# A change to a kernel

A Trainium2 kernel in raw Bass. Each change is traced through the code before it is run; then its result is given, and at the end why.

## The inputs

From the reference program:

~~~python
D_MODEL = 1024
BATCH = 1
SEQ = 128
DEPTH = 2
DEC_BATCH = 1
DEC_SEQ = 512
PAST_LEN = 128
GRID_W = 64
MIX_W = D_MODEL
N_GROUPS = 4
GW = MIX_W // N_GROUPS
CONV_K = 31
GLA_HEADS = 4
GLA_DK = GW // GLA_HEADS
GLA_DV = GW // GLA_HEADS
GLA_LR = 16
GLA_TAU = 16.0
GDN_HEADS = 4
GDN_DK = GW // GDN_HEADS
GDN_DV = GW // GDN_HEADS
GDN_CONV_K = 3
SC_K = 3
CHUNK = 64
D_FF = 2816
N_EXPERTS = 8
TOP_K = 2
D_FF_EXPERT = 1408
N_DENSE = (DEPTH + 1) // 2
N_MOE = DEPTH // 2
ALPHA = (2 * DEPTH) ** 0.25
BETA_INIT = (8 * DEPTH) ** -0.25
EPS = 1e-5
IN_SIZES = (GW, GW,
            GW, GW, GW, GW,
            2 * GLA_LR,
            GW, GW, GW, GW,
            GDN_HEADS,
            2 * GDN_HEADS,
            GW, GW, GW)
N_IN = 13 * GW + 2 * GLA_LR + 3 * GDN_HEADS
kernel_name = "hybrid_bidir_diffusion_trunk_step"
~~~

The reference program's inputs, by name, type and shape:

~~~text
x_prompt: float32 [1, 128, 1024]
x_sample: float32 [1, 512, 1024]
c: float32 [1, 1024]
state_gla: float32 [1, 2, 2, 4, 64, 64]
state_gdn: float32 [1, 2, 2, 4, 64, 64]
c_ctx: float32 [1024]
w_ada: float32 [2, 1024, 6144]
b_ada: float32 [2, 6144]
w_in: float32 [2, 1024, 3372]
w_out: float32 [2, 1024, 1024]
conv_w: float32 [2, 31, 256]
conv_b: float32 [2, 256]
conv_ln_g: float32 [2, 256]
conv_ln_b: float32 [2, 256]
conv_pw: float32 [2, 256, 256]
gla_w_lr: float32 [2, 2, 16, 256]
gla_b_lr: float32 [2, 2, 256]
gla_norm_g: float32 [2, 256]
gdn_conv_w: float32 [2, 3, 768]
gdn_a_log: float32 [2, 2, 4]
gdn_dt_bias: float32 [2, 2, 4]
gdn_norm_g: float32 [2, 256]
sc_conv_w: float32 [2, 3, 256]
ln1_g: float32 [2, 1024]
ln1_b: float32 [2, 1024]
ln2_g: float32 [2, 1024]
ln2_b: float32 [2, 1024]
ffn_w_gate: float32 [1, 1024, 2816]
ffn_w_up: float32 [1, 1024, 2816]
ffn_w_down: float32 [1, 2816, 1024]
moe_router: float32 [1, 1024, 8]
moe_w_gate: float32 [1, 8, 1024, 1408]
moe_w_up: float32 [1, 8, 1024, 1408]
moe_w_down: float32 [1, 8, 1408, 1024]
~~~

## The kernel

This version passes the check below. Parts that the changes do not touch are left out, as marked.

~~~python
from contextlib import ExitStack
import concourse.bass as bass
from concourse import mybir
F32 = mybir.dt.float32
BF16 = mybir.dt.bfloat16
F32R = mybir.dt.float32r
I32 = mybir.dt.int32
U32 = mybir.dt.uint32
ALU = mybir.AluOpType
ACT = mybir.ActivationFunctionType
AX = mybir.AxisListType
P = 128
class Signal:
    def __init__(self, sem):
        self.sem = sem
        self.n = 0
        self.base = 0
    def up(self, k=1):
        self.n += k
        return k
    def at(self, value):
        return self.base + value
def trunk_kernel(nc, a, out):
    DEPTH, D, N_IN = a["w_in"].shape
    CTX = a["x_prompt"].shape[1]
    LAT = a["x_sample"].shape[1]
    T = CTX + LAT
    TT = T // P
    KD = D // P
    GRID_W = 64
    ROWS = LAT // GRID_W
# ... lines 32 to 34 left out
    DK = a["state_gla"].shape[4]
    LR = a["gla_w_lr"].shape[2]
    GLA_TAU = 16.0
    CHUNK = 64
    NCH = T // CHUNK
    NE = a["moe_w_gate"].shape[1]
    FE = a["moe_w_gate"].shape[3]
    FT = FE // P
    DENSE = a["ffn_w_gate"].shape[2] // FE
    ALPHA = (2 * DEPTH) ** 0.25
    EPS = 1e-5
    QSCALE = DK ** -0.5
    SEQS = ((0, CTX), (CTX, T))
    SHORT = ((0, 512), (512, T))
    assert D == 1024 and J == 2 and H == 4 and DK == 64 and CTX == P and T == 640 and FE == 11 * P
    UW = T + 4
    names = ["aval", "agate", "gq", "gk", "gv", "gg", "lr", "dq", "dk", "dv", "dgate", "bd", "sb", "sc", "sx"]
    widths = {n: GW for n in names} | {"lr": 2 * LR, "bd": 3 * H}
    in_tiles, slot, col = [], {}, 0
# ... lines 54 to 61 left out
    U = len(in_tiles)
# ... lines 63 to 73 left out
        at, o = {}, 0
# ... lines 75 to 83 left out
    PER_EXPERT = 2 * FT + KD
    assert PER_EXPERT % RING == 0
    ctx = ExitStack()
    with ctx:
        def sb(name, shape, dt=F32):
            return ctx.enter_context(nc.sbuf_tensor(name, shape, dt))
        signals = {}
        def sem(name, l=None):
            if l is None or name not in signals:
                signals[name] = Signal(ctx.enter_context(nc.semaphore(name)))
            signals[name].base = signals[name].n
            return signals[name]
# ... lines 96 to 98 left out
        x_sum = sb("x_sum", [P, T])
        mod = sb("mod", [P, 6 * KD, 2])
# ... lines 101 to 103 left out
        ident = sb("ident", [P, P])
# ... lines 105 to 119 left out
        psum = ctx.enter_context(nc.psum_tensor("psum", [P, 4, 1024], F32))
        def bank(n):
            return psum[:, n // 2, (n % 2) * 512:(n % 2) * 512 + 512]
        ctx.enter_context(nc.allow_non_contiguous_dma(reason="small loads"))
        PADC = CONV_K // 2
# ... lines 125 to 135 stand in the diff
            mix = lower.enter_context(nc.sbuf_tensor(f"mix_{tag}", [P, KD, T], F32))
            x_rows = [h[:].rearrange("p k t -> p (k t)")[:, t * D:(t + 1) * D] for t in range(TT)]
# ... lines 138 to 160 stand in the diff
        ring_used = sem("ring_used")
# ... lines 162 to 167 left out
        for l in range(DEPTH):
            blocks = [(a["w_ada"][l], m * P, P, KD) for m in range(6 * KD)]
            parts["ada", l] = (sum(map(len, stream)), len(blocks))
            stream.append(blocks)
            blocks = [(a["w_in"][l], c, n, KD) for _, _, c, n in in_tiles]
            parts["in", l] = (sum(map(len, stream)), len(blocks))
            stream.append(blocks)
            blocks = [(a["w_out"][l], m * P, P, KD) for m in range(KD)]
# ... lines 176 to 197 left out
        def load_block(eng, n):
# ... lines 199 to 201 left out
            if flat[n] is None:
# ... lines 203 to 205 left out
                dst = ring_view(s, k)
            else:
                w, c, m, k = flat[n]
                src, dst = column_block(w, c, m), ring_view(s, k, m)
            eng.dma_start(dst, src).then_inc(ring_loaded[s].sem, 16)
        def load_ahead(eng, part, turn=0, queues=1):
            base, count = parts[part]
            for n in range(base + RING, base + count + RING):
                if n < len(flat) and n % queues == turn:
                    load_block(eng, n)
# ... lines 216 to 221 stand in the diff
                ins.then_inc(consts.sem, consts.up())
# ... lines 223 to 277 left out
                def _(sp):
                    sp.dma_start(x_rows[0], a["x_prompt"][0]).then_inc(x_in.sem, x_in.up(16))
                    sp.dma_start(h[:].rearrange("p k t -> p (k t)")[:, D:TT * D].rearrange("p (t f) -> p t f", f=D),
                                 a["x_sample"][0].rearrange("(t p) f -> p t f", p=P)).then_inc(x_in.sem, x_in.up(16))
                    for n in range(RING):
                        load_block(sp, n)
# ... lines 284 to 297 left out
                def _(act):
                    for l in range(0, DEPTH, 2):
                        for dst, src in parameter_rows(l):
                            act.dma_start(dst, src).then_inc(stage_in.sem, stage_in.up(16))
# ... lines 302 to 323 left out
                def _(act):
                    for s, n in ((0, "c_ctx"), (1, "c")):
                        nc.scalar.activation(cond[:, :, s], pb[:, 0, at_b[n]:at_b[n] + KD], ACT.Silu)
# ... lines 327 to 420 left out
                def _(dve):
                    for k in range(0, KD, 2):
                        for s, (t0, t1) in enumerate(SEQS):
                            nc.vector.tensor_scalar(h[:, k, t0:t1], x[:, k, t0:t1], mod[:, (c + 1) * KD + k, s:s + 1],
                                                    mod[:, c * KD + k, s:s + 1], ALU.mult, ALU.add)
                @block.scalar
                def _(act):
                    for k in range(1, KD, 2):
                        for s, (t0, t1) in enumerate(SEQS):
                            nc.scalar.activation(h[:, k, t0:t1], x[:, k, t0:t1], ACT.Identity,
                                                 scale=mod[:, (c + 1) * KD + k, s:s + 1],
                                                 bias=mod[:, c * KD + k, s:s + 1])
# ... lines 433 to 485 left out
                def _(sp):
                    load_ahead(sp, ("in", l))
# ... lines 488 to 688 left out
                    def turn(i):
                        if i >= 2:
                            pe.wait_ge(copied[i % 2].sem, copied[i % 2].at(i // 2))
                        for t in range(TT):
                            ins = nc.tensor.transpose(psum[:, 2 + i % 2, t * P:(t + 1) * P],
                                                      jobs[i][0][:, t * P:(t + 1) * P], ident[:])
                        ins.then_inc(turned.sem, turned.up())
# ... lines 696 to 875 left out
                def _(act):
                    for t in range(TT):
                        act.wait_ge(outs.sem, outs.at(t + 1))
                        dst = u[:, slot["gv"]:slot["gv"] + J, t * P:(t + 1) * P]
                        nc.scalar.activation(dst, bank(6 + t % 2)[:, 0:J * P].rearrange("p (j c) -> p j c", j=J),
                                                     ACT.Copy).then_inc(kept.sem, kept.up())
# ... lines 882 to 902 left out
                def _(pe):
                    for j in range(J):
                        pe.wait_ge(scalar_done.sem, scalar_done.at(j + 1))
                        for c0, c1 in SHORT:
                            ins = nc.tensor.matmul(psum[:, j, c0:c1], head_sum[:], tmp[:, j, c0:c1], start=True, stop=True)
                        ins.then_inc(tensor_done.sem, tensor_done.up())
# ... lines 909 to 1174 left out
                                    ins = nc.tensor.matmul(b2[:, hd * P:(hd + 1) * P], B["X"][:, hd, :], B["TiT"][:, hd, :],
                                                           start=True, stop=True)
# ... lines 1177 to 1205 left out
                                ins = nc.tensor.matmul(b2[r0:r0 + DK, j * DK:(j + 1) * DK], B["KD"][:, hd, :],
                                                       B["VN"][:, hd, :], start=True, stop=True)
# ... lines 1208 to 1229 left out
                            nc.scalar.activation(B["D"], B["D"], ACT.Exp).then_inc(scalar_done.sem, scalar_done.up())
# ... lines 1231 to 1265 left out
                            nc.gpsimd.tensor_tensor(B["D"], B["D"], until[:, s:s + 1, :].to_broadcast([P, H, P]), ALU.mult)\
# ... lines 1267 to 1296 left out
                            nc.vector.tensor_tensor(B["D"], v3(4 * s), gz, ALU.subtract)\
# ... lines 1298 to 1300 left out
                            nc.vector.tensor_scalar(B["D"], B["D"], 0.0, None, ALU.min)\
# ... lines 1302 to 1332 left out
                            nc.vector.tensor_tensor(B["KD"], k_tok[:, t, :].rearrange("p (h e) -> p h e", h=H), bt, ALU.mult)\
# ... lines 1334 to 1452 left out
        HALF = T // 2
# ... lines 1454 to 1457 left out
        def split_products(pair, w_high, w_low, k_tiles, high, low, before=None):
# ... lines 1459 to 1468 left out
        def project_out(l):
# ... lines 1470 to 1475 left out
            with ExitStack() as own:
                def tensor(name, shape):
                    return own.enter_context(nc.sbuf_tensor(f"out_{name}_{l}", shape, F32R))
                mh, ml = tensor("mix_high", [P, KD, T]), tensor("mix_low", [P, KD, T])
                wh, wl = tensor("weights_high", [P, 2, KD * P]), tensor("weights_low", [P, 2, KD * P])
                with nc.Block() as block:
                    @block.sync
                    def _(sp):
                        load_ahead(sp, ("out", l))
# ... lines 1485 to 1513 left out
                    def _(dve):
# ... lines 1515 to 1525 left out
                        for m in range(KD):
# ... lines 1527 to 1535 left out
                            ins.then_inc(added.sem, added.up())
                    @block.gpsimd
                    def _(pool):
                        for m in range(1, KD):
                            pool.wait_ge(added.sem, added.at(m + 1))
                            if m > 1:
                                pool.wait_ge(summed.sem, summed.at(m - 1))
# ... lines 1543 to 1548 stand in the diff
            logits = area[:, 0:TT * NE].rearrange("p (t n) -> p t n", t=TT)
# ... lines 1550 to 1552 left out
            share = area[:, 160:170].rearrange("p (i t) -> p i t", i=2)
            comb = area[:, 200:240].rearrange("p (t n) -> p t n", t=TT)
            part = area[:, 240:280].rearrange("p (t n) -> p t n", t=TT)
            numbers = area[:, 280:320].rearrange("p (t n) -> p t n", t=TT)
# ... lines 1557 to 1581 stand in the diff
                        for k in range(KD):
                            ins = nc.tensor.matmul(psum[:, 0, t * NE:(t + 1) * NE], h[:, k, t * P:(t + 1) * P],
# ... lines 1584 to 1598 left out
                    for s in range(TT):
                        nc.tensor.matmul(psum[:, 0, TT * NE:(TT + 1) * NE], ones.to_broadcast([P, P]),
                                         chosen[:, s, :], start=(s == 0), stop=(s == TT - 1))
                    nc.tensor.matmul(psum[:, 0, 512:512 + P], ones.to_broadcast([P, P]), until[:, 0, :],
# ... lines 1603 to 1618 stand in the diff
                        ins.then_inc(inner.sem, inner.up())
                        dve.wait_ge(inner.sem, inner.n)
# ... lines 1621 to 1630 left out
                    nc.vector.tensor_tensor(chosen, comb, part, ALU.add).then_inc(chosen_ready.sem, chosen_ready.up())
                    nc.vector.tensor_tensor(share[:, 1, :], top[:, :, 1], top[:, :, 0], ALU.subtract)\
                        .then_inc(lead.sem, lead.up())
                    dve.wait_ge(lead_exp.sem, lead_exp.at(1))
# ... lines 1635 to 1651 stand in the diff
                        step(nc.vector.tensor_scalar(slot_number[:, t:t + 1], psum[:, 0, 512 + P:512 + P + 1],
                                                     float(t * P), None, ALU.add))
                    full = counting.rearrange("p (b c) -> p b c", c=STEP)[:, 0:NS - 1, STEP - 1]
                    step(nc.vector.tensor_tensor(over, total.unsqueeze(2).to_broadcast([P, NE, NS - 1]),
# ... lines 1656 to 1662 stand in the diff
                        act.wait_ge(turned.sem, turned.at(t + 1))
                        nc.scalar.activation(h_rows[:, t, :], psum[:, 1 + t % 3, :], ACT.Copy)\
# ... lines 1665 to 1675 stand in the diff
            slot_taken = sem("ffn_slot_taken", l)
            high_done, low_done = sem("ffn_weights_high", l), sem("ffn_weights_low", l)
            modulated, m_high, m_low = (sem(f"ffn_{n}", l) for n in ("modulated", "trunk_high", "trunk_low"))
            x_scaled = sem("ffn_x_scaled", l)
            gates, hid, hid_high, hid_low = (sem(f"ffn_{n}", l) for n in ("gates", "hidden", "hidden_high", "hidden_low"))
            added = sem("ffn_added", l)
            summed = sem("ffn_summed", l)
            upper.close()
            lower.close()
            with ExitStack() as own:
                def tensor(name, shape, dt):
                    return own.enter_context(nc.sbuf_tensor(f"ffn_{name}_{l}", shape, dt))
# ... lines 1688 to 1696 left out
                with nc.Block() as block:
# ... lines 1698 to 1816 left out
                    def _(pool):
# ... lines 1818 to 1821 left out
                        with pool.Fori(0, turns) as e:
                            for m in range(1, KD):
                                pool.wait_ge(added.sem, e * KD + (added.base + m + 1))
                                if m > 1:
                                    pool.wait_ge(summed.sem, e * (KD - 1) + (summed.base + m - 1))
                                nc.gpsimd.tensor_tensor(x_sum[:], x[:, 0, :] if m == 1 else x_sum[:], x[:, m, :], ALU.add)\
                                    .then_inc(summed.sem, 1)
                            pool.wait_ge(summed.sem, e * (KD - 1) + (summed.base + KD - 1))
            place_lower(f"after_{l}")
# ... lines 1831 to 1857 stand in the diff
                    if i + RING < PER_EXPERT or not last:
                        src, k = expert_block(l, e + (i + RING) // PER_EXPERT, (i + RING) % PER_EXPERT)
                        eng.dma_start(ring_view(n % RING, k), src).then_inc(ring_loaded[n % RING].sem, 16)
# ... lines 1861 to 1901 stand in the diff
                            ins.then_inc(ring_used.sem, 1)
                        for m in range(KD):
                            n = base + 2 * FT + m
                            pe.wait_ge(ring_loaded[n % RING].sem, (e * (PER_EXPERT // RING) + (n // RING + 1)) * 16)
                            if m == 0:
                                pe.wait_ge(gates.sem, e * FT + FT)
                            if m >= 4:
                                pe.wait_ge(outputs_in[m % 2].sem, e * HALF + ((m - 4) // 2 + 1))
                            w = ring_view(n % RING, FT)
                            for k in range(FT):
                                if m == 0:
                                    pe.wait_ge(hid.sem, e * FT + (k + 1))
                                for c0, c1 in pieces(width):
# ... lines 1915 to 1941 stand in the diff
                            turn_or_wider(widths, 1 if widths[0] < NARROW_WIDTHS else len(widths) // 2)
                        def turn_or_wider(widths, cut):
# ... lines 1944 to 1947 left out
                                narrow_first(widths[:cut])
# ... lines 1949 to 1962 stand in the diff
                            if f >= 2:
# ... lines 1964 to 2008 stand in the diff
                            nc.vector.tensor_tensor(hidden[f], tmp[:, f % 2, :], psum[:, (2 * f + 1) % 4, 0:T],
                                                    ALU.mult).then_inc(hid.sem, 1)
# ... lines 2011 to 2041 stand in the diff
            with nc.Block() as block:
                @block.tensor
                def _(pe):
                    for t in range(TT):
                        if t >= 4:
                            pe.wait_ge(copied.sem, copied.at(t - 3))
                        for k in range(KD):
                            ins = nc.tensor.transpose(psum[:, t % 4, k * P:(k + 1) * P], x[:, k, t * P:(t + 1) * P], ident[:])
                        ins.then_inc(turned.sem, turned.up())
                @block.vector
                def _(dve):
                    for t in range(TT):
                        dve.wait_ge(turned.sem, turned.at(t + 1))
                        nc.vector.tensor_copy(rows[t], psum[:, t % 4, :]).then_inc(copied.sem, copied.up())
                @block.sync
                def _(sp):
                    for t in range(TT):
                        sp.wait_ge(copied.sem, copied.at(t + 1))
                        dst = out["yp"][0] if t == 0 else out["ys"][0, (t - 1) * P:t * P, :]
                        sp.dma_start(dst, rows[t]).then_inc(stored.sem, stored.up(16))
                    sp.wait_ge(stored.sem, stored.at(16 * TT))
# ... lines 2063 to 2095 left out
    sp, ss = inputs["x_prompt"].shape, inputs["x_sample"].shape
# ... lines 2097 to 2101 left out
~~~

## The check

Each version is built for the chip and then run in the instruction-level simulator with its race detector on. The run must end, and the outputs must be finite and agree with the reference within bounds. A version can fail by a data race, a semaphore race, a deadlock, NaN or inf, wrong values, a read of memory that it has not written, or a refusal by the build. The simulator fills memory that was never written with NaN and refuses most reads of bytes that still belong to an earlier tile.

## Change 1, to the kernel above

~~~diff
--- before.py
+++ after.py
@@ -125,11 +125,10 @@
         CW = T + PADC
         WW = 688
         STEP = P // 4
-        FEW = 2 * P
-        assert TT * D <= FT * UW and 2 * T + TT * T + 64 <= 4 * T + 4 * WW and FT + 2 * NE + 1 <= U and TT * FEW <= 2 * T
+        assert TT * D <= NE * UW and FT + 2 * NE <= U
         lower, upper = ctx.enter_context(ExitStack()), ctx.enter_context(ExitStack())
         h = mix = h_rows = u = work = tmp = wide = x_rows = conv_in = conv = hidden = None
-        weight_rows = place_rows = counting = onehot = onehot_few = places = slot_number = steps_used = y_rows = None
+        slot_number = steps_used = y_rows = x_slots = None
         def place_lower(tag):
             nonlocal h, mix, h_rows, x_rows
             h = lower.enter_context(nc.sbuf_tensor(f"h_{tag}", [P, KD, T], F32))
@@ -138,23 +137,20 @@
             h_rows = mix[:].rearrange("p k t -> p (k t)").rearrange("p (t f) -> p t f", t=TT)
         def place_upper(tag):
             nonlocal u, work, tmp, wide, conv_in, conv, hidden
-            nonlocal weight_rows, place_rows, counting, onehot, onehot_few, places, slot_number, steps_used, y_rows
+            nonlocal slot_number, steps_used, y_rows, x_slots
             u = upper.enter_context(nc.sbuf_tensor(f"u_{tag}", [P, U, UW], F32))
             work = upper.enter_context(nc.sbuf_tensor(f"work_{tag}", [P, 4 * T + 4 * WW], F32))
             tmp = work[:, 0:4 * T].rearrange("p (a t) -> p a t", a=4)
             wide = work[:, 4 * T:4 * T + 4 * WW].rearrange("p (a t) -> p a t", a=4)
             conv_in, conv = wide[:, 0:J, :], wide[:, J:2 * J, :]
             hidden = [u[:, f, 0:T] for f in range(FT)]
-            weight_rows = u[:, FT:FT + NE, 0:T]
-            place_rows = u[:, FT + NE:FT + 2 * NE, 0:T]
-            counting = u[:, FT + 2 * NE, 0:T]
-            onehot = work[:, 2 * T:2 * T + TT * T].rearrange("p (t n) -> p t n", t=TT)
-            rest = work[:, 2 * T + TT * T:4 * T + 4 * WW]
-            onehot_few = work[:, 0:TT * FEW].rearrange("p (t n) -> p t n", t=TT)
-            places = rest[:, 0:TT * (NE + 1)].rearrange("p (e t) -> p e t", t=TT)
+            def token_rows(first):
+                return u[:, first:first + NE, :].rearrange("p s w -> p (s w)")[:, 0:TT * D]\
+                    .rearrange("p (b f) -> p b f", b=TT)
+            y_rows, x_slots = token_rows(FT), token_rows(FT + NE)
+            rest = wide[:, 1, :]
             slot_number = rest[:, 48:48 + TT]
             steps_used = rest[:, 56:56 + NE].bitcast(I32)
-            y_rows = u[:].rearrange("p s w -> p (s w)")[:, 0:TT * D].rearrange("p (b f) -> p b f", b=TT)
         place_lower("first")
         place_upper("first")
         ring_loaded = [sem(f"ring_loaded{s}") for s in range(RING)]
@@ -216,6 +212,8 @@
         def block_landed(eng, n):
             eng.wait_ge(ring_loaded[n % RING].sem, ring_loaded[n % RING].at(16 * (n // RING + 1)))
         x_in = sem("x_loaded")
+        sorted_in = nc.dram_tensor("tokens_by_expert", (2 * T, D), F32).ap()
+        sorted_out = nc.dram_tensor("results_by_expert", (2 * T, D), F32).ap()
         def constants(pool):
             consts = sem("masks_built")
             def built(ins):
@@ -1543,6 +1541,12 @@
                             nc.gpsimd.tensor_tensor(x_sum[:], x[:, 0, :] if m == 1 else x_sum[:], x[:, m, :], ALU.add)\
                                 .then_inc(summed.sem, summed.up())
             place_upper(f"closing_{l}")
+        BEYOND = 2 * NE * T
+        def token_tables():
+            row_of = wide[:, 1, 400:400 + 2 * TT].bitcast(I32).rearrange("p (i t) -> p i t", i=2)
+            slot_row = wide[:, 1, 420:420 + NE * TT].bitcast(I32).rearrange("p (n t) -> p n t", n=NE)
+            share = wide[:, 0, 160:160 + 2 * TT].rearrange("p (i t) -> p i t", i=2)
+            return row_of, slot_row, share
         def route(l):
             ones = until[:, 0, P - 1:P]
             area = wide[:, 0, :]
@@ -1557,25 +1561,43 @@
             chosen = area[:, 320:360].rearrange("p (t n) -> p t n", t=TT)
             total = area[:, 360:360 + NE]
             steps = area[:, 368:368 + NE]
+            ends = wide[:, 1, 100:100 + NE]
+            starts = wide[:, 1, 110:110 + NE]
+            ones_few = wide[:, 1, 120:120 + NE]
+            position = wide[:, 1, 140:180].rearrange("p (t n) -> p t n", t=TT)
+            picked = wide[:, 1, 180:220].rearrange("p (t n) -> p t n", t=TT)
+            row_f = wide[:, 1, 220:230].rearrange("p (i t) -> p i t", i=2)
+            slot_f = wide[:, 1, 240:280].rearrange("p (n t) -> p n t", n=NE)
+            used_f = wide[:, 1, 280:320].rearrange("p (n t) -> p n t", n=NE)
+            counting = wide[:, 2, 0:T]
             NS = T // STEP
             over = area[:, 400:400 + NE * (NS - 1)].rearrange("p (n b) -> p n b", n=NE)
             numbers_built = sem("route_numbers", l)
             ranks = sem("route_ranks", l)
             ranks_read = sem("route_ranks_read", l)
             logits_ready = sem("route_logits", l)
-            spread = sem("route_spread", l)
-            spread_read = sem("route_spread_read", l)
             turned = sem("route_turned", l)
             turned_read = sem("route_turned_read", l)
+            blank = sem("route_slots_blank", l)
             lead = sem("route_lead", l)
             lead_exp = sem("route_lead_exp", l)
             inner = sem("route_inner", l)
             chosen_ready = sem("route_chosen", l)
+            sent = sem("route_rows_sent", l)
+            row_of, slot_row, _ = token_tables()
             with nc.Block() as block:
                 @block.gpsimd
                 def _(pool):
                     for n in range(NE):
                         nc.gpsimd.memset(numbers[:, :, n], float(n)).then_inc(numbers_built.sem, numbers_built.up())
+                    nc.gpsimd.memset(x_slots, 0.0).then_inc(blank.sem, blank.up())
+                    pool.wait_ge(ranks_read.sem, ranks_read.at(1))
+                    pool.wait_ge(turned_read.sem, turned_read.at(TT))
+                    for t in range(TT):
+                        for i in range(2):
+                            pool.indirect_dma_start(sorted_in, bass.IndirectOffsetOnAxis(ap=row_of[:, i, t:t + 1], axis=0),
+                                                    h_rows[:, t, :], None).then_inc(sent.sem, sent.up(16))
+                    pool.wait_ge(sent.sem, sent.at(16 * 2 * TT))
                 @block.tensor
                 def _(pe):
                     for t in range(TT):
@@ -1603,16 +1625,6 @@
                                      start=True, stop=True)
                     nc.tensor.matmul(psum[:, 0, 512 + P:512 + P + 2], until[:, 0, :], ones.to_broadcast([P, 2]),
                                      start=True, stop=True).then_inc(ranks.sem, ranks.up())
-                    pe.wait_ge(ranks_read.sem, ranks_read.at(1))
-                    pe.wait_ge(turned_read.sem, turned_read.at(TT))
-                    for i in range(2 * NE):
-                        if i >= 4:
-                            pe.wait_ge(spread_read.sem, spread_read.at(i - 3))
-                        for t in range(TT):
-                            col = comb[:, t, i // 2:i // 2 + 1] if i % 2 == 0 else places[:, i // 2, t:t + 1]
-                            ins = nc.tensor.matmul(psum[:, i % 4, t * P:(t + 1) * P], col.to_broadcast([P, P]),
-                                                   ident[:], start=True, stop=True)
-                        ins.then_inc(spread.sem, spread.up())
                 @block.vector
                 def _(dve):
                     def step(ins):
@@ -1635,17 +1647,18 @@
                     step(nc.vector.tensor_scalar(share[:, 0, :], share[:, 1, :], 1.0, None, ALU.add))
                     step(nc.vector.reciprocal(share[:, 0, :], share[:, 0, :]))
                     step(nc.vector.tensor_tensor(share[:, 1, :], share[:, 1, :], share[:, 0, :], ALU.mult))
-                    dve.wait_ge(chosen_ready.sem, chosen_ready.at(1))
-                    for dst, i in ((comb, 0), (part, 1)):
-                        step(nc.vector.tensor_tensor(dst, dst, share[:, i, :].unsqueeze(2).to_broadcast([P, TT, NE]),
-                                                     ALU.mult))
-                    step(nc.vector.tensor_tensor(comb, comb, part, ALU.add))
+                    step(nc.vector.memset(ones_few, 1.0))
                     dve.wait_ge(ranks.sem, ranks.at(1))
-                    nc.vector.memset(places[:, NE, :], 0.0)
-                    step(nc.vector.tensor_tensor(places[:, 0:NE, :].rearrange("p e t -> p t e"),
-                                                 psum[:, 0, 0:TT * NE].rearrange("p (t n) -> p t n", t=TT),
-                                                 chosen, ALU.mult))
                     step(nc.vector.tensor_copy(total, psum[:, 0, TT * NE:(TT + 1) * NE]))
+                    step(nc.vector.tensor_tensor_scan(ends, ones_few, total, 0.0, ALU.mult, ALU.add))
+                    step(nc.vector.scalar_tensor_tensor(out=starts, in0=ends, scalar=-1.0, in1=total,
+                                                        op0=ALU.add, op1=ALU.subtract))
+                    step(nc.vector.tensor_tensor(position, psum[:, 0, 0:TT * NE].rearrange("p (t n) -> p t n", t=TT),
+                                                 starts.unsqueeze(1).to_broadcast([P, TT, NE]), ALU.add))
+                    for i, own in ((0, comb), (1, part)):
+                        step(nc.vector.tensor_tensor(picked, position, own, ALU.mult))
+                        step(nc.vector.tensor_reduce(row_f[:, i, :], picked, axis=AX.X, op=ALU.add))
+                    step(nc.vector.tensor_copy(row_of, row_f))
                     for t in range(TT):
                         step(nc.vector.tensor_scalar(counting[:, t * P:(t + 1) * P], psum[:, 0, 512:512 + P],
                                                      float(t * P), None, ALU.add))
@@ -1656,7 +1669,14 @@
                                                  full.unsqueeze(1).to_broadcast([P, NE, NS - 1]), ALU.is_gt))
                     step(nc.vector.tensor_reduce(steps, over, axis=AX.X, op=ALU.add))
                     step(nc.vector.tensor_scalar(steps, steps, 1.0, float(P // STEP), ALU.add, ALU.max))
-                    nc.vector.tensor_copy(steps_used, steps).then_inc(ranks_read.sem, ranks_read.up())
+                    step(nc.vector.tensor_copy(steps_used, steps))
+                    step(nc.vector.tensor_tensor(used_f, total.unsqueeze(2).to_broadcast([P, NE, TT]),
+                                                 slot_number.unsqueeze(1).to_broadcast([P, NE, TT]), ALU.is_ge))
+                    step(nc.vector.tensor_scalar(used_f, used_f, -float(BEYOND), float(BEYOND), ALU.mult, ALU.add))
+                    step(nc.vector.tensor_tensor(slot_f, slot_number.unsqueeze(1).to_broadcast([P, NE, TT]),
+                                                 starts.unsqueeze(2).to_broadcast([P, NE, TT]), ALU.add))
+                    step(nc.vector.tensor_tensor(slot_f, slot_f, used_f, ALU.add))
+                    nc.vector.tensor_copy(slot_row, slot_f).then_inc(ranks_read.sem, ranks_read.up())
                 @block.scalar
                 def _(act):
                     for t in range(TT):
@@ -1665,11 +1685,6 @@
                             .then_inc(turned_read.sem, turned_read.up())
                     act.wait_ge(lead.sem, lead.at(1))
                     nc.scalar.activation(share[:, 1, :], share[:, 1, :], ACT.Exp).then_inc(lead_exp.sem, lead_exp.up())
-                    for i in range(2 * NE):
-                        act.wait_ge(spread.sem, spread.at(i + 1))
-                        dst = (weight_rows, place_rows)[i % 2][:, i // 2, :]
-                        nc.scalar.activation(dst, psum[:, i % 4, 0:T], ACT.Copy)\
-                            .then_inc(spread_read.sem, spread_read.up())
         def feed_forward(l):
             base, count = parts["ffn", l]
             turns = count // PER_EXPERT
@@ -1831,27 +1846,32 @@
             place_upper(f"after_{l}")
         def mixture(l):
             base, count = parts["ffn", l]
-            slot_taken = [sem(f"moe_slot_taken_by_{q}", l) for q in ("sync", "scalar")]
-            gathered = sem("moe_gathered", l)
+            slot_taken = sem("moe_slot_taken", l)
+            fetched = sem("moe_tokens_fetched", l)
+            tokens_turned = sem("moe_tokens_turned", l)
             tokens_in = [sem(f"moe_tokens_in_by_{e}", l) for e in ("scalar", "vector")]
-            few_ready = sem("moe_few_ready", l)
-            rest_ready = sem("moe_rest_ready", l)
-            place_ready = sem("moe_place_ready", l)
             gates = sem("moe_gates", l)
             hid = sem("moe_hidden", l)
             outputs_in = [sem(f"moe_outputs_in_by_{e}", l) for e in ("scalar", "vector")]
             turned = sem("moe_outputs_turned", l)
             rows_in = [sem(f"moe_rows_in_by_{e}", l) for e in ("scalar", "vector")]
-            spread = sem("moe_spread", l)
+            rows_out = sem("moe_rows_out", l)
+            first_in, second_in = sem("moe_first_choice_in", l), sem("moe_second_choice_in", l)
+            weighted, combined = sem("moe_first_weighted", l), sem("moe_combined", l)
+            back = sem("moe_sums_turned", l)
             added = sem("moe_added", l)
             x_scaled = sem("moe_x_scaled", l)
             summed = sem("moe_summed", l)
             HALF = KD // 2
+            row_of, slot_row, share = token_tables()
+            first_rows, second_rows = x_slots, h_rows
             WIDTHS = (4, 5, 6, 7, 8, 10, 12, 14, 16, 18, 20)
             NARROW_WIDTHS = 7
             assert WIDTHS[0] == P // STEP and WIDTHS[-1] == T // STEP
             def pieces(width):
                 return [(c0, min(c1, width)) for c0, c1 in SHORT if c0 < width]
+            def pair_of(b):
+                return min(b, 3)
             with nc.Block() as block:
                 def load(eng, e, i, last):
                     n = base + i
@@ -1861,41 +1881,75 @@
                 @block.sync
                 def _(sp):
                     def turn(e, last):
-                        for i in range(0, PER_EXPERT, 2):
+                        for i in range(PER_EXPERT):
                             sp.wait_ge(ring_used.sem, e * PER_EXPERT + (base + i + 1))
-                            sp.sem_inc(slot_taken[0].sem, 1)
+                            sp.sem_inc(slot_taken.sem, 1)
                             load(sp, e, i, last)
                     with sp.Fori(0, NE - 1) as e:
                         turn(e, False)
                     turn(NE - 1, True)
+                @block.gpsimd
+                def _(pool):
+                    def fetch(e):
+                        for b in range(TT):
+                            pool.indirect_dma_start(x_slots[:, b, :], None, sorted_in,
+                                                    bass.IndirectOffsetOnAxis(ap=slot_row[:, e, b:b + 1], axis=0),
+                                                    bounds_check=2 * T - 1, oob_is_err=False)\
+                                .then_inc(fetched.sem, fetched.up(16))
+                    fetch(0)
+                    for k in range(KD):
+                        nc.gpsimd.tensor_scalar(x[:, k, :], x[:, k, :], ALPHA, None, ALU.mult)\
+                            .then_inc(x_scaled.sem, x_scaled.up())
+                    for e in range(NE):
+                        pool.wait_ge(tokens_turned.sem, tokens_turned.at(TT * (e + 1)))
+                        if e + 1 < NE:
+                            pool.wait_ge(fetched.sem, fetched.at(16 * TT * (e + 1)))
+                            fetch(e + 1)
+                        for q in range(2):
+                            pool.wait_ge(rows_in[q].sem, rows_in[q].at(TT * (e + 1)))
+                        for b in range(TT):
+                            pool.indirect_dma_start(sorted_out,
+                                                    bass.IndirectOffsetOnAxis(ap=slot_row[:, e, b:b + 1], axis=0),
+                                                    y_rows[:, b, :], None, bounds_check=2 * T - 1, oob_is_err=False)\
+                                .then_inc(rows_out.sem, rows_out.up(16))
+                    pool.wait_ge(rows_out.sem, rows_out.at(16 * TT * NE))
+                    for t in range(TT):
+                        for i, (dst, done) in enumerate(((first_rows, first_in), (second_rows, second_in))):
+                            pool.indirect_dma_start(dst[:, t, :], None, sorted_out,
+                                                    bass.IndirectOffsetOnAxis(ap=row_of[:, i, t:t + 1], axis=0))\
+                                .then_inc(done.sem, done.up(16))
+                    for m in range(1, KD):
+                        pool.wait_ge(added.sem, added.at(KD + m + 1))
+                        if m > 1:
+                            pool.wait_ge(summed.sem, summed.at(m - 1))
+                        nc.gpsimd.tensor_tensor(x_sum[:], x[:, 0, :] if m == 1 else x_sum[:], x[:, m, :], ALU.add)\
+                            .then_inc(summed.sem, summed.up())
                 @block.tensor
                 def _(pe):
                     def turn(e, width):
-                        blocks = [(b, min(P, width - b * P)) for b in range((width + P - 1) // P)]
-                        pe.wait_ge(few_ready.sem, e + 1)
-                        pe.wait_ge(added.sem, e * KD)
-                        if width > FEW:
-                            pe.wait_ge(rest_ready.sem, e + 1)
-                        picks = [(0, min(width, FEW), onehot_few)] + [(max(c0, FEW), c1, onehot)
-                                                                       for c0, c1 in pieces(width) if c1 > FEW]
-                        for m in range(KD):
-                            if m >= 4:
-                                pe.wait_ge(tokens_in[m % 2].sem, e * HALF + ((m - 4) // 2 + 1))
-                            for c0, c1, pick in picks:
-                                for t in range(TT):
-                                    ins = nc.tensor.matmul(psum[:, m % 4, c0:c1], h_rows[:, t, m * P:(m + 1) * P],
-                                                           pick[:, t, c0:c1], start=(t == 0), stop=(t == TT - 1))
-                            ins.then_inc(gathered.sem, 1)
-                        pe.wait_ge(tokens_in[0].sem, e * HALF + HALF - 1)
+                        blocks = range((width + P - 1) // P)
+                        fill = TT - len(blocks)
+                        for q in range(2):
+                            pe.wait_ge(rows_in[q].sem, e * TT)
+                        pe.wait_ge(fetched.sem, e * (16 * TT) + 16 * TT)
+                        for b in blocks:
+                            if b == 4:
+                                for q in range(2):
+                                    pe.wait_ge(tokens_in[q].sem, e * TT + 4)
+                            for m in range(KD):
+                                ins = nc.tensor.transpose(psum[:, pair_of(b), m * P:(m + 1) * P],
+                                                          x_slots[:, b, m * P:(m + 1) * P], ident[:])
+                            ins.then_inc(tokens_turned.sem, 1 + (fill if b == blocks[-1] else 0))
                         for i in range(2 * FT):
                             n = base + i
                             pe.wait_ge(ring_loaded[n % RING].sem, (e * (PER_EXPERT // RING) + (n // RING + 1)) * 16)
-                            if i >= 4:
+                            if i < 4:
+                                for q in range(2):
+                                    pe.wait_ge(tokens_in[q].sem, e * TT + (max(i + 1, len(blocks)) if i < 3 else TT))
+                            else:
                                 pe.wait_ge(hid.sem, e * FT + ((i - 4) // 2 + 1))
                             w = ring_view(n % RING, KD)
                             for k in range(KD):
-                                if i == 0:
-                                    pe.wait_ge(tokens_in[k % 2].sem, e * HALF + (k // 2 + 1))
                                 for c0, c1 in pieces(width):
                                     ins = nc.tensor.matmul(psum[:, i % 4, c0:c1], w[:, k, :], h[:, k, c0:c1],
                                                            start=(k == 0), stop=(k == KD - 1))
@@ -1915,27 +1969,16 @@
                                     ins = nc.tensor.matmul(psum[:, m % 4, c0:c1], w[:, k, :], hidden[k][:, c0:c1],
                                                            start=(k == 0), stop=(k == FT - 1))
                             ins.then_inc(ring_used.sem, 1)
-                        for m in range(KD):
-                            if m < 4:
-                                pe.wait_ge(outputs_in[m % 2].sem, e * HALF + ((m + 4) // 2 + 1))
-                            else:
-                                pe.wait_ge(rows_in[m % 2].sem, e * HALF + ((m - 4) // 2 + 1))
-                            for b, n in blocks:
-                                ins = nc.tensor.transpose(psum[0:n, m % 4, b * P:(b + 1) * P],
-                                                          h[:, m, b * P:b * P + n], ident[:])
-                            ins.then_inc(turned.sem, 1)
-                        pe.wait_ge(place_ready.sem, e * TT + TT)
-                        for m in range(KD):
-                            if m < 4:
-                                pe.wait_ge(rows_in[m % 2].sem, e * HALF + ((m + 4) // 2 + 1))
-                            else:
-                                pe.wait_ge(added.sem, e * KD + (m - 3))
-                            for b, n in blocks:
-                                for c0, c1 in SHORT:
-                                    ins = nc.tensor.matmul(psum[:, m % 4, c0:c1], y_rows[0:n, b, m * P:(m + 1) * P],
-                                                           onehot[0:n, b, c0:c1], start=(b == 0),
-                                                           stop=(b == len(blocks) - 1))
-                            ins.then_inc(spread.sem, 1)
+                        for b in blocks:
+                            if b == 4:
+                                for q in range(2):
+                                    pe.wait_ge(rows_in[q].sem, e * TT + 4)
+                            for m in range(KD):
+                                if b == 0:
+                                    pe.wait_ge(outputs_in[m % 2].sem, e * HALF + (max(m, 4 + m % 2) // 2 + 1))
+                                ins = nc.tensor.transpose(psum[:, pair_of(b), m * P:(m + 1) * P],
+                                                          h[:, m, b * P:(b + 1) * P], ident[:])
+                            ins.then_inc(turned.sem, 1 + (fill if b == blocks[-1] else 0))
                     with pe.Fori(0, NE) as e:
                         used = pe.value_load(steps_used[0:1, bass.ds(e, 1)], min_val=P // STEP, max_val=T // STEP)
                         def narrow_first(widths):
@@ -1949,14 +1992,21 @@
                             with pe.Else():
                                 narrow_first(widths[cut:])
                         narrow_first(WIDTHS)
+                    for t in range(TT):
+                        pe.wait_ge(combined.sem, combined.at(t + 1))
+                        if t == 4:
+                            pe.wait_ge(added.sem, added.at(KD))
+                        for m in range(KD):
+                            ins = nc.tensor.transpose(psum[:, m // 2, (m % 2) * 512 + (t % 4) * P:(m % 2) * 512 + (t % 4 + 1) * P],
+                                                      second_rows[:, t, m * P:(m + 1) * P], ident[:])
+                        ins.then_inc(back.sem, back.up())
                 @block.scalar
                 def _(act):
-                    for k in range(KD):
-                        nc.scalar.mul(x[:, k, :], x[:, k, :], ALPHA).then_inc(x_scaled.sem, x_scaled.up())
-                    def turn(e, last):
-                        for m in range(0, KD, 2):
-                            act.wait_ge(gathered.sem, e * KD + (m + 1))
-                            nc.scalar.activation(h[:, m, :], psum[:, m % 4, 0:T], ACT.Copy)\
+                    with act.Fori(0, NE) as e:
+                        for b in range(TT):
+                            act.wait_ge(tokens_turned.sem, e * TT + (b + 1))
+                            nc.scalar.activation(h[:, 0:4, b * P:(b + 1) * P],
+                                                 bank(2 * pair_of(b)).rearrange("p (m c) -> p m c", m=4), ACT.Copy)\
                                 .then_inc(tokens_in[0].sem, 1)
                         for f in range(FT):
                             act.wait_ge(ring_used.sem, e * PER_EXPERT + (base + 2 * f + 1))
@@ -1964,45 +2014,27 @@
                                 act.wait_ge(hid.sem, e * FT + (f - 1))
                             nc.scalar.activation(tmp[:, f % 2, :], psum[:, (2 * f) % 4, 0:T], ACT.Silu)\
                                 .then_inc(gates.sem, 1)
-                            if f >= 1:
-                                load(act, e, 2 * f - 1, last)
                         for m in range(0, KD, 2):
                             act.wait_ge(ring_used.sem, e * PER_EXPERT + (base + 2 * FT + m + 1))
                             nc.scalar.activation(h[:, m, :], psum[:, m % 4, 0:T], ACT.Copy)\
                                 .then_inc(outputs_in[0].sem, 1)
-                            load(act, e, 2 * FT + m - 1, last)
-                        act.wait_ge(ring_used.sem, e * PER_EXPERT + (base + PER_EXPERT))
-                        act.sem_inc(slot_taken[1].sem, 1)
-                        load(act, e, PER_EXPERT - 1, last)
-                        for m in range(0, KD, 2):
-                            act.wait_ge(turned.sem, e * KD + (m + 1))
-                            nc.scalar.activation(y_rows[:, :, m * P:(m + 1) * P],
-                                                 psum[:, m % 4, 0:T].rearrange("p (b f) -> p b f", b=TT),
-                                                 ACT.Copy).then_inc(rows_in[0].sem, 1)
-                    with act.Fori(0, NE - 1) as e:
-                        turn(e, False)
-                    turn(NE - 1, True)
+                        act.wait_ge(rows_out.sem, e * (16 * TT))
+                        for b in range(TT):
+                            act.wait_ge(turned.sem, e * TT + (b + 1))
+                            nc.scalar.activation(y_rows[:, b, 0:512], bank(2 * pair_of(b)), ACT.Copy)\
+                                .then_inc(rows_in[0].sem, 1)
+                    for t in range(TT):
+                        act.wait_ge(first_in.sem, first_in.at(16 * (t + 1)))
+                        nc.scalar.activation(first_rows[:, t, :], first_rows[:, t, :], ACT.Copy, scale=share[:, 0, t:t + 1])\
+                            .then_inc(weighted.sem, weighted.up())
                 @block.vector
                 def _(dve):
-                    dve.wait_ge(x_scaled.sem, x_scaled.at(KD))
-                    def pick(e, dst, c0, c1, done):
-                        nc.vector.tensor_tensor(dst[:, :, c0:c1],
-                                                counting[:, c0:c1].unsqueeze(1).to_broadcast([P, TT, c1 - c0]),
-                                                places[:, bass.ds(e, 1), :].rearrange("p a t -> p (a t)")
-                                                .unsqueeze(2).to_broadcast([P, TT, c1 - c0]),
-                                                ALU.is_equal).then_inc(done.sem, 1)
-                    pick(0, onehot_few, 0, FEW, few_ready)
                     with dve.Fori(0, NE) as e:
-                        pick(e, onehot, FEW, T, rest_ready)
-                        for m in range(1, KD, 2):
-                            dve.wait_ge(gathered.sem, e * KD + (m + 1))
-                            nc.vector.tensor_copy(h[:, m, :], psum[:, m % 4, 0:T]).then_inc(tokens_in[1].sem, 1)
                         for b in range(TT):
-                            nc.vector.scalar_tensor_tensor(
-                                out=onehot[:, b, :], in0=place_rows[:, bass.ds(e, 1), :].rearrange("p a t -> p (a t)"),
-                                scalar=slot_number[:, b:b + 1],
-                                in1=weight_rows[:, bass.ds(e, 1), :].rearrange("p a t -> p (a t)"),
-                                op0=ALU.is_equal, op1=ALU.mult).then_inc(place_ready.sem, 1)
+                            dve.wait_ge(tokens_turned.sem, e * TT + (b + 1))
+                            nc.vector.tensor_copy(h[:, 4:8, b * P:(b + 1) * P],
+                                                  bank(2 * pair_of(b) + 1).rearrange("p (m c) -> p m c", m=4))\
+                                .then_inc(tokens_in[1].sem, 1)
                         for f in range(FT):
                             dve.wait_ge(gates.sem, e * FT + f + 1)
                             dve.wait_ge(ring_used.sem, e * PER_EXPERT + (base + 2 * f + 2))
@@ -2011,31 +2043,30 @@
                         for m in range(1, KD, 2):
                             dve.wait_ge(ring_used.sem, e * PER_EXPERT + (base + 2 * FT + m + 1))
                             nc.vector.tensor_copy(h[:, m, :], psum[:, m % 4, 0:T]).then_inc(outputs_in[1].sem, 1)
-                        for m in range(1, KD, 2):
-                            dve.wait_ge(turned.sem, e * KD + (m + 1))
-                            nc.vector.tensor_copy(y_rows[:, :, m * P:(m + 1) * P],
-                                                  psum[:, m % 4, 0:T].rearrange("p (b f) -> p b f", b=TT))\
+                        dve.wait_ge(rows_out.sem, e * (16 * TT))
+                        for b in range(TT):
+                            dve.wait_ge(turned.sem, e * TT + (b + 1))
+                            nc.vector.tensor_copy(y_rows[:, b, 512:D], bank(2 * pair_of(b) + 1))\
                                 .then_inc(rows_in[1].sem, 1)
-                        pick(e + 1, onehot_few, 0, FEW, few_ready)
-                        dve.wait_ge(added.sem, e * KD)
-                        dve.wait_ge(summed.sem, e * (KD - 1) + summed.base)
-                        for m in range(KD):
-                            dve.wait_ge(spread.sem, e * KD + (m + 1))
-                            for s, (t0, t1) in enumerate(SEQS):
-                                ins = nc.vector.scalar_tensor_tensor(
-                                    out=x[:, m, t0:t1], in0=psum[:, m % 4, t0:t1], scalar=mod[:, 5 * KD + m, s:s + 1],
-                                    in1=x[:, m, t0:t1], op0=ALU.mult, op1=ALU.add)
-                            ins.then_inc(added.sem, 1)
-                @block.gpsimd
-                def _(pool):
-                    with pool.Fori(0, NE) as e:
-                        for m in range(1, KD):
-                            pool.wait_ge(added.sem, e * KD + (added.base + m + 1))
-                            if m > 1:
-                                pool.wait_ge(summed.sem, e * (KD - 1) + (summed.base + m - 1))
-                            nc.gpsimd.tensor_tensor(x_sum[:], x[:, 0, :] if m == 1 else x_sum[:], x[:, m, :], ALU.add)\
-                                .then_inc(summed.sem, 1)
-                        pool.wait_ge(summed.sem, e * (KD - 1) + (summed.base + KD - 1))
+                    for t in range(TT):
+                        dve.wait_ge(weighted.sem, weighted.at(t + 1))
+                        dve.wait_ge(second_in.sem, second_in.at(16 * (t + 1)))
+                        nc.vector.scalar_tensor_tensor(out=second_rows[:, t, :], in0=second_rows[:, t, :],
+                                                       scalar=share[:, 1, t:t + 1], in1=first_rows[:, t, :],
+                                                       op0=ALU.mult, op1=ALU.add).then_inc(combined.sem, combined.up())
+                    dve.wait_ge(x_scaled.sem, x_scaled.at(KD))
+                    dve.wait_ge(back.sem, back.at(4))
+                    for m in range(KD):
+                        for s, (t0, t1) in ((0, (0, CTX)), (1, (CTX, 4 * P))):
+                            ins = nc.vector.scalar_tensor_tensor(
+                                out=x[:, m, t0:t1], in0=bank(m)[:, t0:t1], scalar=mod[:, 5 * KD + m, s:s + 1],
+                                in1=x[:, m, t0:t1], op0=ALU.mult, op1=ALU.add)
+                        ins.then_inc(added.sem, added.up())
+                    dve.wait_ge(back.sem, back.at(5))
+                    for m in range(KD):
+                        nc.vector.scalar_tensor_tensor(
+                            out=x[:, m, 4 * P:T], in0=bank(m)[:, 0:P], scalar=mod[:, 5 * KD + m, 1:2],
+                            in1=x[:, m, 4 * P:T], op0=ALU.mult, op1=ALU.add).then_inc(added.sem, added.up())
         def finish():
             turned, copied, stored = sem("end_turned"), sem("end_copied"), sem("end_stored")
             rows = [u[:, 2 * t:2 * t + 2, :].rearrange("p s w -> p (s w)")[:, 0:D] for t in range(TT)]
~~~

### Trace

1. Hunks in order.
 - Setup: `counting`, `places` and the one-hots leave; `y_rows` = u[11:19], `x_slots` = u[19:27]; `rest` = wide[:,1,:].
 - Two DRAM tensors of 1280 rows, `sorted_in` and `sorted_out`.
 - `token_tables`: `row_of`, `slot_row`, `share`.
 - `route`: pool blanks `x_slots` and scatters ten blocks (`sent`); PE and ACT lose the spread loops; DVE computes rows and slots.
 - `mixture`: SP loads all blocks; pool fetches and scatters per expert; PE transposes on `pair_of(b)`; ACT and DVE evacuate half rows; the tail gathers (`first_in`, `second_in`), weights, combines, transposes and adds.

2. Do the new views overlap? Eight slots of 644 give 5152 words for 5120. The old assert required FT+2*NE+1 = 28 <= U, so slot 26 exists. `hidden` takes 0..10. In wide[:,1]: slot_number 48-53, steps 56-64, ends 100-108, starts 110-118, ones 120-128, position 140-180, picked 180-220, row_f 220-230, slot_f 240-280, used_f 280-320, row_of 400-410, slot_row 420-460. `counting` lies in wide[:,2]. `over` is area 400-552, clear of share 160-170. No overlap.

3. Are the rows right? `starts` = ends - 1 - total and the rank counts from 1, so the first token of expert 0 gets 1+(-1) = 0, and the last row is 1279. The `until` product gives p+1, so `slot_number` starts at 1 and `is_ge` keeps exactly `total` slots. Unused slots gain 10240, above the bound 1279. Each token owns two distinct rows, so all 1280 rows are written, with unique indices. `step` orders each DVE producer from `total` to `slot_f`, and `ranks_read` rises on the last table write. Values hold.

4. Can the scatter read `h_rows` early? Pool waits `turned_read.at(TT)` and `ranks_read.at(1)`, then `sent` at 160, the total of all ten. The block ends after that. Before a skipped row is transposed, the memset has filled `x_slots`; later skips leave an earlier expert's finite rows.

5. Fetching. Expert 0 raises `fetched` to 80 and PE waits e*80+80. Expert 1 is issued only after `fetched` reaches 80 and `tokens_turned` reaches 5; middle e=4 waits 400 and 25 before fetch(5). The last fetch makes 640, which PE waits for. Every wait asks for everything issued so far, so no other DMA can make up the count.

6. Token transposes, one block long: fill = 4, so one increment of 5. ACT and DVE then copy stale banks for b=1..4 into h columns above 128, which matmuls for that width do not read. i=0 waits 1, i=1 waits 2, i=2 waits 3 and i=3 waits 5, matching pairs 0,1,2,3. With five blocks, b=4 reuses pair 3 after tokens_in reaches 4. ACT takes the even bank and DVE the odd one. Compute increments above 1 are not shown refused; the question stays small.

7. Output transposes. At b=0, m=0 waits 3 even outputs (0,2,4), m=1 waits 3 odd ones, and m=6 and 7 wait 4. Pair 0 is free at m=1 and the rest by the end of b=0. b=4 waits rows_in+4. The next expert waits `rows_in` e*TT on both engines before touching pair 0.

8. Result rows. ACT and DVE wait `rows_out` e*80 before overwriting `y_rows`; pool waits both `rows_in` at 5(e+1) before scattering. For e=7 the wait is 560, and the issued total then is 560. Pool's closing wait is 640. Again all totals, and no wait cycle: PE e+1 needs the fetch that pool issues before it waits on rows_in.

9. Ring. SP waits `ring_used` for block base+i before reloading its slot; n and n+RING share a semaphore but cannot both be in flight. The last turn skips beyond PER_EXPERT. ACT's former loads are covered by SP's full loop.

10. The gathers at the end: pool issues ten with no wait between, five on `first_in` and five on `second_in`, each `.then_inc(done.sem, done.up(16))`. ACT runs `act.wait_ge(first_in.sem, first_in.at(16 * (t + 1)))`: 16, 32, 48, 64, 80. Can another DMA meet the 16? The Trainium skill on DMA says each of the 16 engines posts its own +1 as its share lands, that engines finish independently, and that two in-flight DMAs sharing a semaphore can satisfy a wait before the first has landed. Gather 0 may have 12 increments in and gather 1 four: the sum is 16, while four engines' rows of `first_rows[:,0,:]` are missing.

11. Does something else close it? Common issue on the pool queue does not: that page says nothing orders DMAs across engines. ACT's other waits are on `rows_out`, whose last ones precede the gathers. DVE has the same form, `second_in.at(16 * (t + 1))`, and `weighted` only repeats ACT's weak wait. Only t=4, asking 80, covers its whole set. For t=0..3 the wait is ambiguous on both semaphores.

12. Remaining tail. `back` 4 precedes reading columns 0:512 of eight banks; PE's t=4 waits `added` 8 before rewriting columns 0:128; `back` 5 precedes the last reads. Pool waits `added` 10..16 before summing, so each x tile has both updates. `x_scaled` is waited at 8.

13. Weighing: addressing, PSUM reuse and ring order close. What stays open is the partial waits on `first_in` and `second_in` with five DMAs in flight each, in contrast to the total waits everywhere else in the new code. Stale rows would be a consequence; the semaphore fault comes first. Some doubt remains on whether the detector treats one software queue as ordered. The forecast is a semaphore race.

Verdict before the run: it fails with a semaphore race (chance of passing: 36 in 100).

### Result

The version failed with a semaphore race.

~~~text
SemaphoreRace: Activation (I-21301) waits for semaphore $228 moe_first_choice_in >= 16, which can be met by Pool (I-15366) (incremented it to 16) and also by Pool (I-15390) (incremented it to 80): on hardware the wait may pass after either.
~~~

## Trying a fix

Steps 10 and 11 found it: Activation I-21301 wants `moe_first_choice_in` >= 16, reachable by Pool I-15366 (16) or I-15390 (80). A repair must make each wait count all five gathers, 80; `second_in` has the same slip. Full counts need no extra semaphores.

~~~diff
--- before.py
+++ after.py
@@ -2025,5 +2025,5 @@
                                 .then_inc(rows_in[0].sem, 1)
                     for t in range(TT):
-                        act.wait_ge(first_in.sem, first_in.at(16 * (t + 1)))
+                        act.wait_ge(first_in.sem, first_in.at(16 * TT))
                         nc.scalar.activation(first_rows[:, t, :], first_rows[:, t, :], ACT.Copy, scale=share[:, 0, t:t + 1])\
                             .then_inc(weighted.sem, weighted.up())
@@ -2051,5 +2051,5 @@
                     for t in range(TT):
                         dve.wait_ge(weighted.sem, weighted.at(t + 1))
-                        dve.wait_ge(second_in.sem, second_in.at(16 * (t + 1)))
+                        dve.wait_ge(second_in.sem, second_in.at(16 * TT))
                         nc.vector.scalar_tensor_tensor(out=second_rows[:, t, :], in0=second_rows[:, t, :],
                                                        scalar=share[:, 1, t:t + 1], in1=first_rows[:, t, :],
~~~

Each semaphore receives five increments of 16, so 80 is reached only when every gather on it has landed, and none follows. Pool issues all ten without waiting on `weighted` or `combined`, so the larger count cannot deadlock. What remains is a fault that the first one hid: wrong values, or a conflict seen between the scatters into `sorted_out`, whose rows are disjoint by arithmetic. The counts of `back` and `added` close, so passing is likely. Chance of passing: 77 in 100.

The patched version passed the check.

The pass bears out the cause and its reading of the message. It confirms the two waits of 80 only together, since neither line ran alone, and the patched version was not run on a chip. The fault is cured, with more order than needed: the weighting of t=0 now waits for the first-choice gather of t=4, and its combining for the second-choice gather of t=4, so the overlap of each with later gathers on the same semaphore is given up. The "must" of the try is too strong: a separate semaphore for each gather would also remove the ambiguity.

## Why change 1 failed

By the Trainium skill's DMA page, the ordering an author has is a full completion count. Among DMAs on one semaphore, an increment left out of a wait's count is safe only if ordered after the wait or after the counted increments; gathers 1 to 4 are neither. Before the change no gathers stood here: `spread` counted PE instructions in order.

The results on a chip could be wrong: that page reports stale partitions on trn2, and `first_rows[:, 0, :]` could be scaled before all of it landed (not run).

The trace in hindsight. The forecast was right, and steps 10 and 11 decided it.

Step 7 is imprecise at "Pair 0 is free at m=1". At m=0, PE already waits for `outputs_in[0]` to reach 3, which covers outputs 0, 2 and 4, the last user of pair 0, so it is free at m=0.

Step 3 takes "the rank counts from 1" and the value of the `until` product from lines that are in part left out. Step 11 is false at "ACT's other waits are on `rows_out`": ACT also waits on `tokens_turned`, `ring_used`, `hid` and `turned`, but all of these stand in the expert loop before the gathers, so its conclusion holds.

The result settles step 13's doubt: the checker does not treat gathers issued on one Pool queue as completing in order. The pass of the patched version supports, for the simulator, the closings in the code that the repair leaves alone.

To carry over. When a change issues several DMAs without a wait between them, check that each wait counts every increment on its semaphore that is ordered neither after the wait nor after the increments it counts; a running count per DMA needs a separate semaphore for each transfer or group waited on, or a wait for the full count before the next one is issued, even on one issuing queue.
